# A change to a kernel

A Trainium2 kernel in raw Bass. Each change is traced through the code before it is run; then its result is given, and at the end why.

## The inputs

From the reference program:

~~~python
D_MODEL = 1024
BATCH = 1
SEQ = 1024
DEPTH = 1
ATTN_HEADS = 8
KV_HEADS = 2
HEAD_DIM = 64
ATTN_WIDTH = ATTN_HEADS * HEAD_DIM
KV_WIDTH = KV_HEADS * HEAD_DIM
CONV_CHANNELS = D_MODEL - ATTN_WIDTH
MIX_WIDTH = ATTN_WIDTH + CONV_CHANNELS
IN_WIDTH = ATTN_WIDTH + 2 * KV_WIDTH + 2 * CONV_CHANNELS
CONV_KERNEL = 31
WINDOW = 128
BLOCK = 128
ROPE_THETA = 10000.0
PEER_HEADS = 8
N_KEYS = 128
N_EXPERTS = N_KEYS * N_KEYS
PEER_QDIM = 256
PEER_TOPK = 16
PEER_BLOCK = 128
EPS = 1e-6
NEG = -1e30
kernel_name = "hymba_conformer_swa_peer_block"
_drawn_inputs = setup_inputs
def setup_inputs(seed: int = 0) -> dict:
    key = jax.random.key(seed)
    ks = jax.random.split(key, 20)
    f32 = jnp.float32
    L = DEPTH
    def gain(k, n):
        return (1.0 + 0.02 * jax.random.normal(k, (L, n), f32))
    return {
        "x": jax.random.normal(ks[0], (BATCH, SEQ, D_MODEL), f32),
        "norm_mix_g": gain(ks[1], D_MODEL),
        "w_in": jax.random.normal(ks[2], (L, D_MODEL, IN_WIDTH), f32) * D_MODEL ** -0.5,
        "conv_w": jax.random.normal(ks[3], (L, CONV_KERNEL, CONV_CHANNELS), f32) * CONV_KERNEL ** -0.5,
        "conv_b": 0.02 * jax.random.normal(ks[4], (L, CONV_CHANNELS), f32),
        "conv_ln_g": gain(ks[5], CONV_CHANNELS),
        "conv_ln_b": 0.02 * jax.random.normal(ks[6], (L, CONV_CHANNELS), f32),
        "attn_sinks": 0.5 * jax.random.normal(ks[7], (L, ATTN_HEADS), f32),
        "attn_out_g": gain(ks[8], ATTN_WIDTH),
        "conv_out_g": gain(ks[9], CONV_CHANNELS),
        "w_out": jax.random.normal(ks[10], (L, MIX_WIDTH, D_MODEL), f32) * (0.5 * MIX_WIDTH ** -0.5),
        "norm_ffn_g": gain(ks[11], D_MODEL),
        "peer_w_q": jax.random.normal(ks[12], (L, D_MODEL, PEER_HEADS * PEER_QDIM), f32) * D_MODEL ** -0.5,
        "peer_sub_keys": jax.random.normal(ks[13], (L, PEER_HEADS, 2, N_KEYS, PEER_QDIM // 2), f32) * (PEER_QDIM // 2) ** -0.5,
        "peer_u": jax.random.normal(ks[14], (L, N_EXPERTS, D_MODEL), f32) * D_MODEL ** -0.5,
        "peer_v": jax.random.normal(ks[15], (L, N_EXPERTS, D_MODEL), f32) * 0.5,
        "final_norm_g": (1.0 + 0.02 * jax.random.normal(ks[16], (D_MODEL,), f32)),
    }
def setup_inputs(seed=0):
    import zlib
    import numpy as np
    out = dict(_drawn_inputs(seed))
    spreads = {}
    factors = {'conv_ln_b': 2.792,
     'attn_sinks': 8.0,
     'attn_out_g': 2.986,
     'conv_out_g': 2.864,
     'final_norm_g': 2.86}
    for name, (base, spread) in spreads.items():
        noise = np.random.default_rng([zlib.crc32(name.encode()), seed]).standard_normal(out[name].shape)
        drawn = base * np.exp(spread * noise) if base else spread * noise
        out[name] = __import__('jax').numpy.asarray(drawn.astype(out[name].dtype))
    for name, factor in factors.items():
        out[name] = (out[name] * factor).astype(out[name].dtype)
    return out
~~~

## The kernel

This version passes the check below. Parts that the changes do not touch are left out, as marked.

~~~python
from contextlib import ExitStack
import concourse.bass as bass
from concourse import mybir
P = 128
D = 1024
T = 1024
DK = D // P
NT = T // P
HEADS, KVH, HD = 8, 2, 64
GQ = HEADS // KVH
CONV = 512
CC = CONV // P
# ... lines 13 to 15 left out
NKEY = 128
# ... lines 17 to 20 left out
HALF = T // 2
HT = HALF // P
SUB = 32
HOT = 8
HQ = HOT // 4
BLOCKS = P // HOT
RAW = 4
ROWS = 2
ROWS_CREDIT = ROWS * HQ
BANKS = 2
WIDE = 4
NCAND = WIDE * TOPK + (TOPK - WIDE) * WIDE
STEPS_PICK = 14
PT = 2
PICKED = [4, 0, 5, 6, 7, 1, 2, 3]
TURNED = [p for p in range(NT) if PICKED[p] >= HT]
GC = 4
# ... lines 38 to 50 stand in the diff
CH_GATE = (0, 2, 10, 12)
CH_K, CH_V, CH_Q = 4, 5, 6
NCH = 14
NCH_ALONE = 12
LAST_C = CC - 1
# ... lines 56 to 62 left out
G_END = G_PI + 1
F32 = mybir.dt.float32
F32R = mybir.dt.float32r
U32 = mybir.dt.uint32
BF16 = mybir.dt.bfloat16
# ... lines 68 to 77 stand in the diff
    gates = nc.dram_tensor("gates", (NG, P, HALF // SUB, GC, SUB), F32, kind="Internal").ap()
    hidden = [nc.dram_tensor(f"hidden{p}", (PT * P, PITCH), F32, kind="Internal").ap() for p in range(HT // PT)]
    hidden_items = [h.rearrange("t (e o) -> (t e) o", o=1) for h in hidden]
    x_rows = nc.dram_tensor("x_rows", (2, P, DK, HALF), F32, kind="Internal").ap()
    h_rows = nc.dram_tensor("h_rows", (P, NT, D), F32, kind="Internal").ap()
# ... lines 83 to 85 left out
    def sb(name, shape, dt=F32, where=ctx):
        return where.enter_context(nc.sbuf_tensor(name, shape, dt))
    def at(offset, name, shape, dt=F32):
        with ExitStack() as there:
            if offset:
                there.enter_context(nc.sbuf_tensor(f"below_{name}", [P, offset // 4], F32))
            return there.enter_context(nc.sbuf_tensor(name, shape, dt))
    def sem(name):
        return ctx.enter_context(nc.semaphore(name))
    with ctx:
# ... lines 96 to 99 left out
        acc = sb("acc", [P, NT, D], where=early)
# ... lines 101 to 119 left out
        o_all = acc[:, HT:NT, :].rearrange("p n (e d) -> p (n e) d", e=2)
        HN, MID = 32768, 65536
        wql = at(MID, "wql", [P, 2, DK, P], F32R)
        keys = at(MID + 8192, "keys", [P, HP, NKEY])
        qc = at(MID + 16384, "qc", [P, 2, T])
        swork = at(MID + 24576, "swork", [P, NT, NKEY])
        s16 = at(MID + 28672, "s16", [P, NT, HP, TOPK])
        i16 = at(MID + 36864, "i16", [P, 2, NT, TOPK], U32)
        xh = [at(MID + 40960, "xh0", [P, DK, HALF], F32R), at(MID + 90592, "xh1", [P, DK, HALF], F32R)]
        xl = [at(MID + 57344, "xl0", [P, DK, HALF], F32R), at(MID + 106976, "xl1", [P, DK, HALF], F32R)]
# ... lines 130 to 139 stand in the diff
        selG = at(MID + 6144, "selG", [P, HT, P])
        cand = at(MID + 16384, "cand", [P, PH, NCAND])
        cand2 = at(MID + 19968, "cand2", [P, PH, NCAND])
        best = at(MID + 23552, "best", [P, PH, TOPK])
        bpos = at(MID + 24064, "bpos", [P, PH * TOPK], U32)
        bdig = at(MID + 24576, "bdig", [P, 5, PH * TOPK], U32)
        bdigf = bdig[:, :, :].bitcast(F32)
        ranks = at(MID + 27136, "ranks", [P, 2, PH * TOPK], BF16)
        den = at(MID + 27648, "den", [P, 2, PH])
        idsA = at(MID + 36864, "idsA", [P, HT, P], U32)
        idsE = at(MID + 38912, "idsE", [P, HT, P], U32)
        picks = at(MID + 131552, "picks", [P, 2, PH, TOPK // 2, TOPK, 2], BF16)
        sel3 = at(MID + 139744, "sel3", [P, 3, P])
        idf = at(MID + 2048, "idf", [P, P])
        gbuf = [at(MID + 90592, "gbuf0", [P, NKEY, SUB]), at(16384, "gbuf1", [P, NKEY, SUB])]
        marks = at(MID + 106976, "marks", [P, RAW, 2, HOT // 2, NKEY, 2], BF16)
        hot = at(0, "hot", [P, ROWS, 2, HOT, P])
        vring = [at(MID + offset, f"vring{k}", [P, D]) for k, offset in enumerate(
            (16384, 20480, 24576, 28672, 32768, 74208, 78304, 131552))]
        u_raw = at(HN, "u_raw", [P, 2, D])
        uh = at(HN + 24576, "uh", [P, 2, DK, P], F32R)
        ul = at(MID + 82400, "ul", [P, 2, DK, P], F32R)
        v_raw = at(HN + 8192, "v_raw", [P, VR, D])
        wh = at(MID + 8192, "wh", [P, GC, HALF], F32R)
        hg = at(MID + 135648, "hg", [P, 2, HALF])
        vh = at(MID + 40960, "vh", [P, GC, D], F32R)
        vl = at(MID + 57344, "vl", [P, GC, D], F32R)
        gt = at(HN + 16384, "gt", [P, HALF // SUB, GC, SUB])
        wl = at(MID + 123360, "wl", [P, GC, HALF], F32R)
        fg = at(MID + 90592, "fg", [P, D])
        fjunk = at(HN, "fjunk", [P, D])
        ps = ctx.enter_context(nc.psum_tensor("ps", [P, 8, 512], F32))
# ... lines 172 to 179 left out
        def bank2(b):
            return ps[:, b:b + 2, :].rearrange("p b n -> p (b n)")
        consts_in, rope_in, params_in = sem("consts_in"), sem("rope_in"), sem("params_in")
        xT_in = [sem(f"xT_in{k}") for k in range(DK)]
        x_in = [sem("x_in0"), sem("x_in1")]
        w_in_slot = [sem(f"w_in_slot{k}") for k in range(4)]
        wq_in_slot = [sem(f"wq_in_slot{k}") for k in range(2)]
        wout_in, keys_in = sem("wout_in"), sem("keys_in")
        def sems(names):
            return [sem(n) for n in names.split()]
        pads_ready, sq_ready, sq_used, rms_root, hn_ready = sems("pads_ready sq_ready sq_used rms_root hn_ready")
        proj_ready = sem("proj_ready")
        raw_ready, rot_ready, rope_done, v_copied = sems("raw_ready rot_ready rope_done v_copied")
        gate_out, conv_dve, conv_pool, part_ready, part_out = sems("gate_out conv_dve conv_pool part_ready part_out")
        ln_sum, ln_stat, ln_y, ln_sq, ln_used = sems("ln_sum ln_stat ln_y ln_sq ln_used")
        sc_ready, sm_ready, sc_free, p_ready, pt_ready, pt_copied, o_ready, o_done = sems(
            "sc_ready sm_ready sc_free p_ready pt_ready pt_copied o_ready o_done")
        ao_root, ao_rec, ao_scaled, ao_t, ao_mixed, at_ready, at_added = sems(
            "ao_root ao_rec ao_scaled ao_t ao_mixed at_ready at_added")
# ... lines 199 to 206 stand in the diff
        el_in = [sem("el_in0"), sem("el_in1")]
        act_ready, wA_ready = sems("act_ready wA_ready")
        x_out, x_back = sems("x_out x_back")
        rows_out, rows_in = sem("rows_out"), [sem("rows_in0"), sem("rows_in1")]
        v_got = [sem(f"v_got{k}") for k in range(VS)]
        cb_done, a_done = sems("cb_done a_done")
        hot_eq, hot_plain, hot_scaled, gp_ready, gp_free = sems("hot_eq hot_plain hot_scaled gp_ready gp_free")
        gates_out = [sem("gates_out0"), sem("gates_out1")]
        xh_ready, xl_ready = sem("xh_ready"), sem("xl_ready")
        u_in = [sem(f"u_in{k}") for k in range(2)]
        v_in = [sem(f"v_in{k}") for k in range(GC)]
        g_in = sem("g_in")
        uh_ready, ul_ready, vh_ready, vl_ready = sems("uh_ready ul_ready vh_ready vl_ready")
        hp_ready, gelu_ready, w_ready, wh_ready, wl_ready = sems("hp_ready gelu_ready w_ready wh_ready wl_ready")
        op_ready, op_free = sems("op_ready op_free")
        f_root, f_ready, fg_in = sems("f_root f_ready fg_in")
        f_out = sem("f_out")
# ... lines 224 to 230 left out
        def _(sp):
# ... lines 232 to 241 left out
            sp.dma_start(acc[:, 0:HT, :], x[0:HALF, :].rearrange("(n p) d -> p n d", p=P)).then_inc(x_in[0], 16)
            sp.wait_ge(part_ready, 4)
            sp.dma_start(wide[:, :, :], w_out).then_inc(wout_in, 16)
            sp.wait_ge(ao_t, NT)
            sp.dma_start(acc[:, HT:NT, :], x[HALF:T, :].rearrange("(n p) d -> p n d", p=P)).then_inc(x_in[1], 16)
            def load_wq(m):
# ... lines 248 to 306 stand in the diff
                for c in range(GC):
                    n = g * GC + c
                    if not first or c >= 2:
                        sp.wait_ge(uh_ready, n - 1)
                        sp.wait_ge(ul_ready, n - 1)
                        sp.dma_start(u_raw[:, c % 2, :], uT[g * GC + c]).then_inc(u_in[c % 2], 16)
                    if not first or c >= VR:
                        sp.wait_ge(vh_ready, n - VR + 1)
# ... lines 315 to 326 stand in the diff
            sp.dma_start(fg[:, :], final_g.partition_broadcast(P)).then_inc(fg_in, 16)
            for n in range(NT):
                sp.wait_ge(f_ready, n + 1)
                sp.dma_start(out[n * P:(n + 1) * P, :], acc[:, n, :]).then_inc(f_out, 16)
            sp.wait_ge(f_out, 16 * NT)
        @block.gpsimd
        def _(pool):
# ... lines 334 to 355 left out
            def scale_hot(n):
                i, b = divmod(n, BLOCKS)
                pool.wait_ge(hot_eq, n + 1)
                pool.wait_ge(gp_ready, (n + 1) * HQ)
                gate = selG[:, i, b * HOT:(b + 1) * HOT].rearrange("p (c e) -> p c e", e=2)
                nc.gpsimd.tensor_tensor(hot[:, b % ROWS, 1, :, :].rearrange("p (c e) k -> p c e k", e=2),
                                        marks[:, b % RAW, 1, :, :, :].rearrange("p c k e -> p c e k"),
                                        gate.unsqueeze(3).to_broadcast([P, HOT // 2, 2, NKEY]),
                                        ALU.mult).then_inc(hot_scaled, 1)
            def gather_value(q):
                c, j = divmod(q, PER_GROUP)
                if c >= 2 and j == 0:
                    pool.wait_ge(act_ready, c - 1)
                n, k = divmod(q, P)
                if q % (PT * P) == 0:
                    for slot in range(2 * PT):
                        pool.wait_ge(hst_out[slot], 16 * (NB // 2) * (n // PT + 1))
                nc.gpsimd.indirect_dma_start(
                    out=hsel[:, n, k:k + 1], out_offset=None, in_=hidden_items[n // PT],
                    in_offset=bass.IndirectOffsetOnAxis(ap=idsE[:, n, k:k + 1], axis=0)).then_inc(el_in[c % 2], 16)
            def gather_row(q):
                if q >= VS:
                    pool.wait_ge(cb_done, q - VS + 1)
                n, k = divmod(q, P)
                nc.gpsimd.indirect_dma_start(
                    out=vring[q % VS][:, :], out_offset=None, in_=v_rows,
                    in_offset=bass.IndirectOffsetOnAxis(ap=idsA[:, n, k:k + 1], axis=0)).then_inc(v_got[q % VS], 16)
            pool.sem_inc(hot_scaled, RAW)
            pool.wait_ge(ids_ready, HT)
# ... lines 385 to 403 stand in the diff
            for g in range(NG):
                rows_end = EARLY_ROWS + share(HT * P - EARLY_ROWS, NG - 1, min(g + 1, NG - 1))
                values_end = min(HT * P, early_values + (g + 1) * PER_GROUP)
                while rows < rows_end or values < values_end:
                    if rows < rows_end:
                        gather_row(rows)
                        rows += 1
                    if values < values_end:
                        gather_value(values)
                        values += 1
        @block.scalar
        def _(act):
# ... lines 416 to 423 left out
            def copy_raw(r, blk):
# ... lines 425 to 427 left out
                nc.scalar.copy(tmp[:, r % 2, :], bank2(2 * (blk % 2))).then_inc(raw_ready, 1)
            def gated(c):
                act.wait_ge(proj_ready, CH_GATE[c] + 1)
                nc.scalar.copy(ubuf[:, c, TAPS - 1:], bank2(0)).then_inc(gate_out, 1)
# ... lines 432 to 437 left out
            nc.scalar.copy(vv[:, 1:NT + 1, :].rearrange("p n d -> p (n d)"), bank2(2 * (CH_V % 2))).then_inc(v_copied, 1)
# ... lines 439 to 441 left out
            def copy_part(j):
                act.wait_ge(part_ready, j + 1)
                t0 = j % 2 * HALF
                dst = ubuf[:, LAST_C, TAPS - 1 + t0:TAPS - 1 + t0 + HALF] if j < 2 else hnT[:, 4 + LAST_C, t0:t0 + HALF]
                nc.scalar.copy(dst, ps[:, 7, :]).then_inc(part_out, 1)
# ... lines 447 to 460 left out
            for s in range(NS + 1):
                if s < NS:
                    probs(s)
                if s:
# ... lines 465 to 467 left out
                    nc.scalar.copy(pT[:, :, :].rearrange("p j q -> p (j q)"), bank2(4)).then_inc(pt_copied, 1)
# ... lines 469 to 510 left out
            def split_wq(m):
# ... lines 512 to 514 left out
                nc.scalar.copy(wqh[:, m % 2, :, :], wqbuf[:, m % 2, :, :]).then_inc(wqh_ready, 1)
            def high_x(half, k):
                nc.scalar.copy(xh[half][:, k, :], hnT[:, k, half * HALF:(half + 1) * HALF]).then_inc(xh_ready, 1)
# ... lines 518 to 520 left out
            for n in range(NT):
# ... lines 522 to 525 left out
                nc.scalar.mul(tmp[:, n % 2, :], acc[:, n, :], small[:, 40 + n:41 + n]).then_inc(h_scaled, 1)
# ... lines 527 to 533 left out
            def copy_query(m, half):
                act.wait_ge(q_ready, 2 * m + half + 1)
                if m >= 2:
                    act.wait_ge(ks_ready, 2 * (m - 2) + half + 1)
                nc.scalar.copy(qc[:, m % 2, half * HALF:(half + 1) * HALF], ps[:, 2 * (m % 2) + half, :]).then_inc(q_copied, 1)
            for m in range(HP):
                for half in range(2):
# ... lines 541 to 556 stand in the diff
                    act.wait_ge(hst_out[B % 2 * PT + n], 16 * (B // 2))
                nc.scalar.copy(hst[:, B % 2 * PT + n, :], ps[:, B % 2 * PT + n, :]).then_inc(h1_free, 1)
            def exps(i):
                act.wait_ge(best_ready, i + 1)
                nc.scalar.activation(best[:, :, :], best[:, :, :], ACT.Exp).then_inc(exp_ready, 1)
            def selected(i):
                act.wait_ge(selT_ps, i + 1)
                if i < HT:
                    nc.scalar.copy(selI[:, i, :, :, :], ps[:, 4, 0:2 * P].rearrange("p (d b t) -> p b d t", d=2, b=BLOCKS))
                    nc.scalar.copy(selG[:, i, :], ps[:, 4, 2 * P:3 * P]).then_inc(selT_ready, 1)
            def gather(n):
                i, b = divmod(n, BLOCKS)
                m = n * HOT // SUB
                if b * HOT % SUB == 0 and m >= 2:
                    act.wait_ge(gates_out[m % 2], m // 2 * 16)
                for e in range(HQ):
                    t0 = b * HOT % SUB + e * 4
# ... lines 574 to 632 stand in the diff
                else:
                    act.wait_ge(op_ready, g * 8)
                for c in range(GC):
                    n = g * GC + c
                    act.wait_ge(v_in[c], 16 * (g + 1))
                    nc.scalar.copy(vh[:, c, :], v_raw[:, c % VR, :]).then_inc(vh_ready, 1)
                    act.wait_ge(hp_ready, n + 1)
                    if not first or c >= 2:
                        act.wait_ge(wl_ready, n - 1)
                    nc.scalar.activation(hg[:, c % 2, :], ps[:, c % 2, :], ACT.Gelu).then_inc(gelu_ready, 1)
                    act.wait_ge(w_ready, n + 1)
                    nc.scalar.copy(wh[:, c, :], hg[:, c % 2, :]).then_inc(wh_ready, 1)
                    if c == 1 and g and EARLY_CHUNKS + g - 1 < NG:
                        gelu_values(EARLY_CHUNKS + g - 1)
                    if c < 2:
                        split_u(g, c + 2)
                    elif not last:
                        split_u(g + 1, c - 2)
            def final_squares(n):
                nc.scalar.activation(fjunk[:, :], acc[:, n, :], ACT.Square, accum_out=small[:, n:n + 1])
# ... lines 653 to 656 left out
            group(0, first=True)
# ... lines 658 to 670 left out
        def _(dve):
# ... lines 672 to 756 left out
            def add_attention(n):
                dve.wait_ge(x_in[n // HT], 16)
                dve.wait_ge(at_ready, n + 1)
                nc.vector.tensor_tensor(acc[:, n, :], acc[:, n, :], bank2(4 + 2 * (n % 2)), ALU.add).then_inc(at_added, 1)
# ... lines 761 to 790 left out
            def low_x(half, k):
                dve.wait_ge(xh_ready, half * DK + k + 1)
                nc.vector.tensor_tensor(xl[half][:, k, :], hnT[:, k, half * HALF:(half + 1) * HALF],
                                        xh[half][:, k, :].bitcast(F32), ALU.subtract).then_inc(xl_ready, 1)
            for n in range(NT):
                dve.wait_ge(wo_ready, n + 1)
                nc.vector.tensor_tensor(acc[:, n, :], acc[:, n, :], bank2(2 * (n % 2)), ALU.add).then_inc(h_ready, 1)
# ... lines 798 to 830 left out
            def pick(p, step):
# ... lines 832 to 883 left out
                elif step == 9:
# ... lines 885 to 890 left out
                elif step == 10:
# ... lines 892 to 895 left out
                elif step == 11:
                    dve.drain()
                    if any(t < p for t in TURNED):
                        dve.wait_ge(selT_ps, sum(t < p for t in TURNED))
# ... lines 900 to 902 left out
                elif step in (12, 13):
                    rows = picks[:, :, :, :, :, :].rearrange("p d h c a e -> p (d h c) (a e)")
                    for n in (TOPK, TOPK // 2) if step == 12 else (TOPK // 4, TOPK // 8):
                        dve.drain()
                        to = rows[:, :, 0:n] if n > 2 else sel3[:, 0:2, :].rearrange("p d (c e) -> p (d c) e", e=2)
                        last = nc.vector.tensor_tensor(to, rows[:, :, 0:n], rows[:, :, n:2 * n], ALU.add)
                    if step == 13:
                        last.then_inc(sel_ready, 1)
                        if i < HT:
                            dve.drain()
                            nc.vector.scalar_tensor_tensor(out=idf[:, :], in0=sel3[:, 0, :], scalar=float(NKEY),
                                                           in1=sel3[:, 1, :], op0=ALU.mult, op1=ALU.add)
                            dve.drain()
# ... lines 916 to 924 stand in the diff
                if b == 0:
                    dve.wait_ge(selT_ready, i + 1)
                dve.wait_ge(hot_plain, n + 1)
                dve.wait_ge(hot_scaled, n + 1)
                nc.vector.tensor_tensor(
                    marks[:, b % RAW, :, :, :, :].rearrange("p d c k e -> p (d c) k e"),
                    selI[:, i, b, :, :].rearrange("p d (c e) -> p (d c) e", e=2).unsqueeze(2)
                    .to_broadcast([P, HOT, NKEY, 2]),
                    iota2[:, :, :].unsqueeze(1).to_broadcast([P, HOT, NKEY, 2]), ALU.is_equal).then_inc(hot_eq, 1)
# ... lines 934 to 937 left out
            def low_u(g, c):
                n = g * GC + c
                dve.wait_ge(uh_ready, n + 1)
                nc.vector.tensor_tensor(ul[:, c % 2, :, :].rearrange("p k e -> p (k e)"), u_raw[:, c % 2, :],
                                        uh[:, c % 2, :, :].rearrange("p k e -> p (k e)").bitcast(F32),
# ... lines 943 to 948 stand in the diff
                if q % PER_GROUP == 0:
                    weights(q // PER_GROUP)
                    dve.wait_ge(wA_ready, q // PER_GROUP + 1)
                dve.wait_ge(v_got[q % VS], 16 * (q // VS + 1))
                w = hsel[:, n, k:k + 1]
                if k == 0:
                    if n:
                        dve.wait_ge(a_done, n)
                    nc.vector.tensor_scalar(bank2(6), vring[q % VS][:, :], w, None, ALU.mult).then_inc(cb_done, 1)
                else:
                    dve.wait_ge(cb_done, q)
                    nc.vector.scalar_tensor_tensor(out=bank2(6), in0=vring[q % VS][:, :], scalar=w, in1=bank2(6),
# ... lines 961 to 988 stand in the diff
                def rows(step):
                    for q in range(start + steps[step], start + steps[step + 1]):
                        combine(q)
                for c in range(GC):
                    m = g * GC + c
                    dve.wait_ge(vh_ready, m + 1)
                    nc.vector.tensor_tensor(vl[:, c, :], v_raw[:, c % VR, :], vh[:, c, :].bitcast(F32),
# ... lines 996 to 999 left out
                    nc.vector.tensor_tensor(hg[:, c % 2, :].rearrange("p (s t) -> p s t", t=SUB),
                                            hg[:, c % 2, :].rearrange("p (s t) -> p s t", t=SUB),
                                            gt[:, :, c, :], ALU.mult).then_inc(w_ready, 1)
                    rows(c)
                    dve.wait_ge(wh_ready, m + 1)
                    nc.vector.tensor_tensor(wl[:, c, :], hg[:, c % 2, :], wh[:, c, :].bitcast(F32),
                                            ALU.subtract).then_inc(wl_ready, 1)
                    if c < 2:
                        low_u(g, c + 2)
# ... lines 1009 to 1014 stand in the diff
                    rows(GC + k)
                    if last and k == 5:
                        dve.wait_ge(fg_in, 16)
                        final_tiles(0, HT, 1)
            def final_tiles(n0, n1, roots):
# ... lines 1020 to 1022 left out
                for n in range(n0, n1):
                    nc.vector.scalar_tensor_tensor(out=acc[:, n, :], in0=acc[:, n, :], scalar=small[:, 16 + n:17 + n],
# ... lines 1025 to 1030 left out
        def _(pe):
            mm = nc.tensor.matmul
            pe.wait_ge(consts_in, 16)
            def sum_rows(bank, src, k, n):
                for hb in range(2):
                    last = mm(ps[:, bank + hb, :], ones, src[:, hb * 512:(hb + 1) * 512], start=k == 0, stop=k == n - 1)
# ... lines 1037 to 1040 left out
            def rotate(r):
# ... lines 1042 to 1044 left out
                for hb in range(2):
                    last = mm(ps[:, 4 + hb, :], con[:, C_ROT:C_ROT + P], tmp[:, r % 2, hb * 512:(hb + 1) * 512],
# ... lines 1047 to 1190 left out
            def key_scores(m):
                for half in range(2):
                    pe.wait_ge(q_copied, 2 * m + half + 1)
                    if m >= 2:
                        pe.wait_ge(ks_free, m - 1)
                    for n in range(HT):
                        t0 = half * HALF + n * P
# ... lines 1198 to 1200 left out
            def query(m):
                pe.wait_ge(wqh_ready, m + 1)
                pe.wait_ge(wql_ready, m + 1)
                for half in range(2):
                    if m >= 2:
                        pe.wait_ge(q_copied, 2 * (m - 2) + half + 1)
                    for k in range(DK):
                        if m == 0:
                            pe.wait_ge(xl_ready, half * DK + k + 1)
                        for w, xx in ((wqh, xh[half]), (wqh, xl[half]), (wql, xh[half])):
                            last = mm(ps[:, 2 * (m % 2) + half, :], w[:, m % 2, k, :], xx[:, k, :],
                                      start=k == 0 and xx is xh[half] and w is wqh, stop=k == DK - 1 and w is wql)
# ... lines 1213 to 1218 left out
            def turn_selected(i):
                pe.wait_ge(sel_ready, TURNED[i] + 1)
# ... lines 1221 to 1224 left out
                for d in range(3):
                    last = nc.tensor.transpose(ps[:, 4, d * P:(d + 1) * P], sel3[:, d, :], ident)
                last.then_inc(selT_ps, 1)
            def hot_block(n):
                b = n % BLOCKS
                pe.wait_ge(hot_plain, n + 1 + RAW)
                pe.wait_ge(hot_scaled, n + 1 + RAW)
                for e in range(HQ):
                    pe.wait_ge(gp_free, n * HQ + e + 1)
                    for q in range(4):
# ... lines 1235 to 1267 stand in the diff
                    pe.wait_ge(ul_ready, n + 1)
                    pe.wait_ge(uh_ready, n + 1)
                    if not first or c >= 2:
                        pe.wait_ge(gelu_ready, n - 1)
                    for k in range(DK):
                        for w, xx in ((uh, xh[1]), (uh, xl[1]), (ul, xh[1])):
                            last = mm(ps[:, c % 2, :], w[:, c % 2, k, :], xx[:, k, :],
                                      start=k == 0 and w is uh and xx is xh[1], stop=k == DK - 1 and w is ul)
                    last.then_inc(hp_ready, 1)
                def second(k, cs):
                    tt, dh = k % HT, k // HT
                    for c in cs:
                        for w, v in ((wh, vh), (wh, vl), (wl, vh)):
                            last = mm(ps[:, 2 + k % 4, :], w[:, c, tt * P:(tt + 1) * P], v[:, c, dh * 512:(dh + 1) * 512],
                                      start=c == 0 and w is wh and v is vh, stop=c == GC - 1 and w is wl)
                    return last
                pe.wait_ge(wl_ready, g * GC + GC - 1)
                for k in range(2):
                    if not first:
                        pe.wait_ge(op_free, g * 8 + k - 3)
                    second(k, range(GC - 1))
                pe.wait_ge(wl_ready, g * GC + GC)
                for k in range(2):
                    second(k, [GC - 1]).then_inc(op_ready, 1)
                for k in range(2, 8):
                    if not first or k >= 4:
                        pe.wait_ge(op_free, g * 8 + k - 3)
                    second(k, range(GC)).then_inc(op_ready, 1)
            pe.wait_ge(h1_free, 2 * NB * PT)
            pe.wait_ge(gp_free, HT * BLOCKS * HQ + BANKS)
# ... lines 1298 to 1303 left out
def constants():
# ... lines 1305 to 1309 left out
    half = HD // 2
    for m in range(P):
        first = m % HD < half
# ... lines 1313 to 1322 left out
def kernel(**inputs):
# ... lines 1324 to 1327 left out
    def rows(m):
# ... lines 1329 to 1339 left out
    uT = a["peer_u"][0].reshape(NKEY, P, DK, P).transpose(0, 3, 2, 1).reshape(NKEY, P, D)
    uX = a["peer_u"][0].reshape(NB, WIDTH, DK, P).transpose(0, 3, 2, 1)
# ... lines 1342 to 1360 left out
~~~

## The check

Each version is built for the chip and then run in the instruction-level simulator with its race detector on. The run must end, and the outputs must be finite and agree with the reference within bounds. A version can fail by a data race, a semaphore race, a deadlock, NaN or inf, wrong values, a read of memory that it has not written, or a refusal by the build. The simulator fills memory that was never written with NaN and refuses most reads of bytes that still belong to an earlier tile.

## Change 1, to the kernel above

~~~diff
--- before.py
+++ after.py
@@ -38,13 +38,14 @@
 NG = NKEY // GC
 NB = NKEY // 4
 WIDTH = 4 * P
-KH = DK // 2
+KQ = 2
+QB = DK // KQ
 PITCH = NKEY * P
-HALVES = 2 * NB
+QUARTERS = QB * NB
 HOT_SPAN = 3
 EARLY_ROWS = 96
 EARLY_CHUNKS = 8
-ROWS_FROM = 12
+ROWS_FROM = 24
 VS = 8
 VR = 2
 PER_GROUP = P // (NG // HT)
@@ -68,10 +69,10 @@
 ALU = mybir.AluOpType
 ACT = mybir.ActivationFunctionType
 AX = mybir.AxisListType
-def picks_done(hb):
-    return min(NT * STEPS_PICK, NT * STEPS_PICK * (hb + 1) // HALVES)
-def half_of_step(k):
-    return next(hb for hb in range(HALVES) if picks_done(hb) > k)
+def picks_done(qb):
+    return min(NT * STEPS_PICK, NT * STEPS_PICK * (qb + 1) // QUARTERS)
+def quarter_of_step(k):
+    return next(qb for qb in range(QUARTERS) if picks_done(qb) > k)
 def share(total, parts, n):
     return total * n // parts
 def decoder_block(nc, x, xT, w_in, w_out, w_q, keysT, uT, uX, v_tab, consts, params, final_g, out):
@@ -130,10 +131,12 @@
         i16p = at(MID + 74208, "i16p", [P, NT, HP, TOPK, 2], BF16)
         wqbuf = at(MID + 123360, "wqbuf", [P, 2, DK, P])
         wqh = at(MID + 131552, "wqh", [P, 2, DK, P], F32R)
-        xraw = at(HN, "xraw", [P, 2, KH, WIDTH])
+        xraw = at(HN, "xraw", [P, QB, KQ, WIDTH])
         hst = at(HN + 16384, "hst", [P, 2 * PT, WIDTH])
-        hx = [at(HN + 24576, "hx0", [P, KH, WIDTH], F32R), at(MID + 8192, "hx1", [P, KH, WIDTH], F32R)]
-        lx = [at(MID + 82400, "lx0", [P, KH, WIDTH], F32R), at(MID + 123360, "lx1", [P, KH, WIDTH], F32R)]
+        hx = [at(offset, f"hx{r}", [P, KQ, WIDTH], F32R)
+              for r, offset in enumerate((HN + 24576, HN + 28672, MID + 8192, MID + 12288))]
+        lx = [at(MID + offset, f"lx{r}", [P, KQ, WIDTH], F32R)
+              for r, offset in enumerate((82400, 86496, 123360, 127456))]
         gA = at(MID, "gA", [P, HT, P])
         hsel = at(MID + 2048, "hsel", [P, HT, P])
         selI = at(MID + 4096, "selI", [P, HT, BLOCKS, 2, HOT], BF16)
@@ -199,8 +202,8 @@
         wo_ready, h_ready, h_root, h_rec, h_scaled, h_t, hnT_ready = sems(
             "wo_ready h_ready h_root h_rec h_scaled h_t hnT_ready")
         q_ready, q_copied, ks_ready, ks_free, wqh_ready, wql_ready = sems("q_ready q_copied ks_ready ks_free wqh_ready wql_ready")
-        xraw_in = [sem("xraw_in0"), sem("xraw_in1")]
-        hx_ready, lx_ready, x_half, h1_ready, h1_free = sems("hx_ready lx_ready x_half h1_ready h1_free")
+        xraw_in = [sem(f"xraw_in{r}") for r in range(QB)]
+        hx_ready, lx_ready, x_used, h1_ready, h1_free = sems("hx_ready lx_ready x_used h1_ready h1_free")
         hst_out = [sem(f"hst_out{n}") for n in range(2 * PT)]
         best_ready, exp_ready, sel_ready, selT_ps, selT_ready = sems("best_ready exp_ready sel_ready selT_ps selT_ready")
         ids_ready = sem("ids_ready")
@@ -248,59 +251,53 @@
                 if m >= 2:
                     sp.wait_ge(wql_ready, m - 1)
                 sp.dma_start(wqbuf[:, m % 2, :, :], w_q[m]).then_inc(wq_in_slot[m % 2], 16)
-            def load_x(H):
-                if H >= 2:
-                    sp.wait_ge(lx_ready, H - 1)
+            def load_x(Q):
+                if Q >= QB:
+                    sp.wait_ge(lx_ready, Q - QB + 1)
                 else:
                     sp.wait_ge(xl_ready, 2 * DK)
-                hb = H % HALVES
-                sp.dma_start(xraw[:, H % 2, :, :],
-                             uX[hb // 2, :, hb % 2 * KH:(hb % 2 + 1) * KH, :]).then_inc(xraw_in[H % 2], 16)
+                b, r = divmod(Q % QUARTERS, QB)
+                sp.dma_start(xraw[:, r, :, :], uX[b, :, r * KQ:(r + 1) * KQ, :]).then_inc(xraw_in[r], 16)
             def store_hidden(B):
                 b = B % NB
                 for n in range(PT):
                     sp.wait_ge(h1_free, B * PT + n + 1)
                     sp.dma_start(hidden[B // NB][n * P:(n + 1) * P, b * WIDTH:(b + 1) * WIDTH],
                                  hst[:, B % 2 * PT + n, :]).then_inc(hst_out[B % 2 * PT + n], 16)
-            def write_gates(m):
-                sp.wait_ge(gp_free, (m + 1) * (SUB // 4) + BANKS)
-                sp.dma_start(gates[:, :, m, :, :].rearrange("g p c t -> p g (c t)"),
-                             gbuf[m % 2][:, :, :].rearrange("p (g c) t -> p g (c t)", c=GC)).then_inc(gates_out[m % 2], 16)
             load_wq(0)
             load_wq(1)
             sp.wait_ge(wo_ready, NT)
             sp.dma_start(keys[:, :, :], keysT).then_inc(keys_in, 16)
             load_wq(2)
-            load_x(0)
-            load_x(1)
+            for Q in range(QB):
+                load_x(Q)
             for m in range(3, HP):
                 load_wq(m)
             sp.wait_ge(h_scaled, NT)
             sp.dma_start(h_rows[:, :, :], acc[:, :, :]).then_inc(rows_out, 16)
+            for Q in range(QB, QB + 3):
+                load_x(Q)
             for B in range(2 * NB):
-                for H in (2 * B + 2, 2 * B + 3):
-                    if H < 2 * HALVES:
-                        load_x(H)
+                for Q in range(QB * (B + 1) + 3, min(QB * (B + 2) + 3, 2 * QUARTERS)):
+                    load_x(Q)
                 if B == 1:
                     sp.dma_start(x_rows[0], xh[1][:, :, :].bitcast(F32)).then_inc(x_out, 16)
                     sp.dma_start(x_rows[1], xl[1][:, :, :].bitcast(F32)).then_inc(x_out, 16)
+                if B == 2 * NB - 1:
+                    for c in range(2):
+                        sp.wait_ge(lx_ready, 2 * QUARTERS - QB + c + 1)
+                        sp.dma_start(u_raw[:, c, :], uT[c]).then_inc(u_in[c], 16)
                 store_hidden(B)
-                for m in range(HALF // SUB):
-                    if NB + (HOT_SPAN * SUB // HOT * (m + 1) - 1) // DK + 1 == B:
-                        write_gates(m)
                 if B == NB + HOT_SPAN * HT * BLOCKS // DK + 1:
                     for b in range(2):
                         sp.wait_ge(gates_out[b], 16 * (HALF // SUB // 2))
-                    sp.wait_ge(gp_ready, HT * BLOCKS * HQ + ROWS_CREDIT)
-                    for half in (1, 0):
-                        sp.dma_start(acc[:, half * HT:(half + 1) * HT, :],
-                                     h_rows[:, half * HT:(half + 1) * HT, :]).then_inc(rows_in[half], 16)
                     sp.wait_ge(hot_scaled, HT * BLOCKS + RAW)
                     sp.dma_start(xh[1][:, :, :].bitcast(F32), x_rows[0]).then_inc(x_back, 16)
                     sp.dma_start(xl[1][:, :, :].bitcast(F32), x_rows[1]).then_inc(x_back, 16)
-            for c in range(2):
-                sp.wait_ge(lx_ready, 2 * HALVES)
-                sp.dma_start(u_raw[:, c, :], uT[c]).then_inc(u_in[c], 16)
+                    sp.wait_ge(gp_ready, HT * BLOCKS * HQ + ROWS_CREDIT)
+            def load_rows(half):
+                sp.dma_start(acc[:, half * HT:(half + 1) * HT, :],
+                             h_rows[:, half * HT:(half + 1) * HT, :]).then_inc(rows_in[half], 16)
             def load_gates(g):
                 sp.dma_start(gt[:, :, :, :], gates[g]).then_inc(g_in, 16)
             def load_group(g, first=False):
@@ -315,12 +312,17 @@
                         sp.wait_ge(vl_ready, n - VR + 1)
                     sp.dma_start(v_raw[:, c % VR, :], v_tab[g * GC + c]).then_inc(v_in[c], 16)
                     if c == (0 if first else 1):
-                        if not first:
+                        if first:
+                            for n in range(2 * PT):
+                                sp.wait_ge(hst_out[n], 16 * NB)
+                        else:
                             sp.wait_ge(w_ready, g * GC)
                         load_gates(g)
-            for n in range(2 * PT):
-                sp.wait_ge(hst_out[n], 16 * NB)
+            for c in range(VR):
+                sp.wait_ge(lx_ready, 2 * QUARTERS - VR + c + 1)
             load_group(0, first=True)
+            load_rows(1)
+            load_rows(0)
             for g in range(1, NG):
                 load_group(g)
             sp.wait_ge(hp_ready, NKEY)
@@ -385,19 +387,19 @@
             pool.wait_ge(sel_ready, NT)
             early_values = EARLY_CHUNKS * PER_GROUP
             values = rows = 0
-            for hb in range(HALVES):
+            for qb in range(QUARTERS):
                 for n in range(HT * BLOCKS):
-                    if (HOT_SPAN * n + 2) // KH == hb:
+                    if (HOT_SPAN * n + 2) // KQ == qb:
                         scale_hot(n)
-                todo = values + (4 if hb < 8 else 2)
+                todo = values + (2 if qb < 16 else 1)
                 while values < min(todo, early_values):
                     gather_value(values)
                     values += 1
                 todo = 0
-                if hb >= ROWS_FROM:
-                    todo = VS + share(EARLY_ROWS, HALVES - ROWS_FROM, hb - ROWS_FROM + 1)
-                elif hb >= ROWS_FROM - VS // 2:
-                    todo = rows + 2
+                if qb >= ROWS_FROM:
+                    todo = VS + share(EARLY_ROWS, QUARTERS - ROWS_FROM, qb - ROWS_FROM + 1)
+                elif qb >= ROWS_FROM - VS:
+                    todo = rows + 1
                 while rows < min(todo, EARLY_ROWS):
                     gather_row(rows)
                     rows += 1
@@ -541,16 +543,16 @@
                     copy_query(m, half)
                 if m + 2 < HP:
                     split_wq(m + 2)
-            def high_u(H):
-                B = H // 2
-                act.wait_ge(xraw_in[H % 2], 16 * (B + 1))
-                if H == 1:
+            def high_u(Q):
+                B, r = divmod(Q, QB)
+                act.wait_ge(xraw_in[r], 16 * (B + 1))
+                if Q == 2:
                     act.wait_ge(ks_ready, 2 * HP)
-                elif H >= 2 and H % 2:
+                elif B and r == QB - 1:
                     act.wait_ge(h1_ready, B * PT)
-                elif H >= 2:
-                    act.wait_ge(x_half, B)
-                nc.scalar.copy(hx[H % 2][:, :, :], xraw[:, H % 2, :, :]).then_inc(hx_ready, 1)
+                elif B:
+                    act.wait_ge(x_used, (B - 1) * (QB - 1) + r + 1)
+                nc.scalar.copy(hx[r][:, :, :], xraw[:, r, :, :]).then_inc(hx_ready, 1)
             def evict(B, n):
                 act.wait_ge(h1_ready, B * PT + n + 1)
                 if B >= 2:
@@ -574,59 +576,64 @@
                     act.wait_ge(gp_ready, n * HQ + e + 1 + ROWS_CREDIT)
                     nc.scalar.copy(gbuf[m % 2][:, :, t0:t0 + 4].rearrange("p i t -> p t i"),
                                    ps[:, 4 + e, :].rearrange("p (t i) -> p t i", t=4)).then_inc(gp_free, 1)
+                if (b + 1) * HOT % SUB == 0:
+                    act.wait_ge(gp_free, (n + 1) * HQ + BANKS)
+                    act.dma_start(gates[:, :, m, :, :].rearrange("g p c t -> p g (c t)"),
+                                  gbuf[m % 2][:, :, :].rearrange("p (g c) t -> p g (c t)", c=GC)).then_inc(gates_out[m % 2], 16)
             def plain(i, b):
                 n = i * BLOCKS + b
                 act.wait_ge(hot_eq, n + 1)
                 act.wait_ge(gp_ready, (n + 1) * HQ)
                 nc.scalar.copy(hot[:, b % ROWS, 0, :, :].rearrange("p (c e) k -> p c e k", e=2),
                                marks[:, b % RAW, 0, :, :, :].rearrange("p c k e -> p c e k")).then_inc(hot_plain, 1)
-            def split_half(H):
-                if H < 2 * HALVES:
-                    high_u(H)
+            def split_quarter(Q):
+                if Q < 2 * QUARTERS:
+                    high_u(Q)
                     for p in range(NT):
-                        if half_of_step(p * STEPS_PICK + 6) == H - 1:
+                        if quarter_of_step(p * STEPS_PICK + 6) == Q - 1:
                             exps(p)
             def gelu_values(c):
                 act.wait_ge(el_in[c % 2], 16 * PER_GROUP * (c // 2 + 1))
                 hs = flat(hsel)[:, c * PER_GROUP:(c + 1) * PER_GROUP]
                 nc.scalar.activation(hs, hs, ACT.Gelu).then_inc(act_ready, 1)
-            split_half(0)
-            split_half(1)
-            for H in range(HALVES):
-                if H % 2:
+            for Q in range(QB):
+                split_quarter(Q)
+            for Q in range(QUARTERS):
+                if Q % QB == QB - 1:
                     for n in range(PT):
-                        evict(H // 2, n)
-                if H == HALVES - 1:
+                        evict(Q // QB, n)
+                if Q == QUARTERS - 1:
                     act.sem_inc(gp_free, BANKS)
                     act.sem_inc(hot_plain, RAW)
                     act.wait_ge(rows_out, 16)
-                split_half(H + 2)
+                split_quarter(Q + QB)
                 for i in range(HT):
-                    if half_of_step((TURNED[i] + 1) * STEPS_PICK - 1) == H:
+                    if quarter_of_step((TURNED[i] + 1) * STEPS_PICK - 1) == Q:
                         selected(i)
             for n in range(ROWS):
                 plain(*divmod(n, BLOCKS))
-            for hb in range(HALVES):
-                H = HALVES + hb
-                for kk in range(KH):
-                    n, r = divmod(hb * KH + kk, HOT_SPAN)
+            def split_u(g, c):
+                act.wait_ge(u_in[c % 2], 16 * (g * (GC // 2) + c // 2 + 1))
+                nc.scalar.copy(uh[:, c % 2, :, :].rearrange("p k e -> p (k e)"), u_raw[:, c % 2, :]).then_inc(uh_ready, 1)
+            for qb in range(QUARTERS):
+                Q = QUARTERS + qb
+                for kk in range(KQ):
+                    n, r = divmod(qb * KQ + kk, HOT_SPAN)
                     if r == HOT_SPAN - 1 and n < HT * BLOCKS:
                         gather(n)
                         if n + ROWS < HT * BLOCKS:
                             plain(*divmod(n + ROWS, BLOCKS))
-                if H % 2:
+                if qb == QUARTERS - 1:
+                    for c in range(2):
+                        act.wait_ge(x_used, (2 * NB - 1) * (QB - 1) + c + 1)
+                        split_u(0, c)
+                if Q % QB == QB - 1:
                     for n in range(PT):
-                        evict(H // 2, n)
-                split_half(H + 2)
+                        evict(Q // QB, n)
+                split_quarter(Q + QB)
                 for c in range(EARLY_CHUNKS):
-                    if (6 + 4 * c if c < 2 else 2 + 8 * c) == hb:
+                    if (12 + 8 * c if c < 2 else 4 + 16 * c) == qb:
                         gelu_values(c)
-            def split_u(g, c):
-                act.wait_ge(u_in[c % 2], 16 * (g * (GC // 2) + c // 2 + 1))
-                nc.scalar.copy(uh[:, c % 2, :, :].rearrange("p k e -> p (k e)"), u_raw[:, c % 2, :]).then_inc(uh_ready, 1)
-            act.wait_ge(x_half, 2 * NB)
-            split_u(0, 0)
-            split_u(0, 1)
             def group(g, first=False, last=False):
                 if first:
                     act.wait_ge(h1_ready, 2 * NB * PT)
@@ -916,9 +923,10 @@
                             nc.vector.tensor_copy(idsA[:, i, :], idf[:, :])
                             nc.vector.tensor_scalar(idsE[:, i, :], idf[:, :], par[:, G_PI:G_PI + 1], float(i % PT * P * PITCH),
                                                     ALU.add, ALU.add).then_inc(ids_ready, 1)
-            def low_wide(hb):
-                dve.wait_ge(hx_ready, hb + 1)
-                nc.vector.tensor_tensor(lx[hb % 2][:, :, :], xraw[:, hb % 2, :, :], hx[hb % 2][:, :, :].bitcast(F32),
+            def low_wide(Q):
+                r = Q % QB
+                dve.wait_ge(hx_ready, Q + 1)
+                nc.vector.tensor_tensor(lx[r][:, :, :], xraw[:, r, :, :], hx[r][:, :, :].bitcast(F32),
                                         ALU.subtract).then_inc(lx_ready, 1)
             def mark(i, b):
                 n = i * BLOCKS + b
@@ -943,6 +951,8 @@
                                         ALU.subtract).then_inc(ul_ready, 1)
             def finish(n):
                 dve.wait_ge(cb_done, (n + 1) * P)
+                if n == 0:
+                    dve.wait_ge(rows_in[0], 16)
                 nc.vector.tensor_tensor(acc[:, n, :], acc[:, n, :], bank2(6), ALU.add).then_inc(a_done, 1)
             def combine(q):
                 n, k = divmod(q, P)
@@ -961,28 +971,26 @@
                                                    op0=ALU.mult, op1=ALU.add).then_inc(cb_done, 1)
                 if k == P - 1:
                     finish(n)
-            for H in range(HALVES):
-                low_wide(H)
-                for k in range(picks_done(H - 1) if H else 0, picks_done(H)):
+            for Q in range(QUARTERS):
+                low_wide(Q)
+                for k in range(picks_done(Q - 1) if Q else 0, picks_done(Q)):
                     pick(*divmod(k, STEPS_PICK))
             dve.drain()
             dve.wait_ge(x_out, 32)
             marked = 0
-            for hb in range(HALVES):
-                low_wide(HALVES + hb)
-                while marked < min(HT * BLOCKS, KH * (hb + 1) // HOT_SPAN + 1):
+            for qb in range(QUARTERS):
+                low_wide(QUARTERS + qb)
+                while marked < min(HT * BLOCKS, KQ * (qb + 1) // HOT_SPAN + 1):
                     mark(*divmod(marked, BLOCKS))
                     marked += 1
-                if hb >= ROWS_FROM:
-                    for q in range(share(EARLY_ROWS, HALVES - ROWS_FROM, hb - ROWS_FROM),
-                                   share(EARLY_ROWS, HALVES - ROWS_FROM, hb - ROWS_FROM + 1)):
+                if qb >= ROWS_FROM:
+                    for q in range(share(EARLY_ROWS, QUARTERS - ROWS_FROM, qb - ROWS_FROM),
+                                   share(EARLY_ROWS, QUARTERS - ROWS_FROM, qb - ROWS_FROM + 1)):
                         combine(q)
-            dve.wait_ge(x_half, 2 * NB)
-            low_u(0, 0)
-            low_u(0, 1)
+            for c in range(2):
+                dve.wait_ge(x_used, (2 * NB - 1) * (QB - 1) + c + 1)
+                low_u(0, c)
             dve.wait_ge(h1_ready, 2 * NB * PT)
-            for half in range(2):
-                dve.wait_ge(rows_in[half], 16)
             def group(g, last=False):
                 start, end = (EARLY_ROWS + share(HT * P - EARLY_ROWS, NG - 1, min(n, NG - 1)) for n in (g, g + 1))
                 steps = [share(end - start, GC + 8, n) for n in range(GC + 9)]
@@ -1009,6 +1017,8 @@
                     elif not last:
                         low_u(g + 1, c - 2)
                 for k in range(8):
+                    if g == 0 and k == 0:
+                        dve.wait_ge(rows_in[1], 16)
                     dve.wait_ge(op_ready, g * 8 + k + 1)
                     dst = acc[:, HT + k % HT, (k // HT) * 512:(k // HT + 1) * 512]
                     nc.vector.tensor_tensor(dst, dst, ps[:, 2 + k % 4, :], ALU.add).then_inc(op_free, 1)
@@ -1235,33 +1245,33 @@
                         last = mm(ps[:, 4 + e, q * P:(q + 1) * P], hot[:, b % ROWS, 1, e * 4 + q, :],
                                   hot[:, b % ROWS, 0, e * 4 + q, :], start=True, stop=True)
                     last.then_inc(gp_ready, 1)
-            def hidden_half(H):
-                B = H // 2
-                pe.wait_ge(lx_ready, H + 1)
-                for kk in range(KH):
-                    k = H % 2 * KH + kk
+            def hidden_quarter(Q):
+                B, quarter = divmod(Q, QB)
+                pe.wait_ge(lx_ready, Q + 1)
+                for kk in range(KQ):
+                    k = quarter * KQ + kk
                     for n in range(PT):
-                        t0 = (H // HALVES * PT + n) * P
+                        t0 = (Q // QUARTERS * PT + n) * P
                         if k == 0 and B >= 2:
                             pe.wait_ge(h1_free, (B - 2) * PT + n + 1)
                         for w, u in ((xh[0], hx), (xh[0], lx), (xl[0], hx)):
-                            last = mm(ps[:, B % 2 * PT + n, :], w[:, k, t0:t0 + P], u[H % 2][:, kk, :],
+                            last = mm(ps[:, B % 2 * PT + n, :], w[:, k, t0:t0 + P], u[quarter][:, kk, :],
                                       start=k == 0 and w is xh[0] and u is hx, stop=k == DK - 1 and w is xl[0])
                         if k == DK - 1:
                             last.then_inc(h1_ready, 1)
-                    if k == KH - 1:
-                        last.then_inc(x_half, 1)
-                    hot, r = divmod((H - HALVES) * KH + kk, HOT_SPAN)
+                    if kk == KQ - 1 and quarter < QB - 1:
+                        last.then_inc(x_used, 1)
+                    hot, r = divmod((Q - QUARTERS) * KQ + kk, HOT_SPAN)
                     if 0 <= hot < HT * BLOCKS and r == HOT_SPAN - 1:
                         hot_block(hot)
-            for H in range(HALVES):
-                hidden_half(H)
+            for Q in range(QUARTERS):
+                hidden_quarter(Q)
                 for i in range(HT):
-                    if half_of_step((TURNED[i] + 1) * STEPS_PICK - 1) == H:
+                    if quarter_of_step((TURNED[i] + 1) * STEPS_PICK - 1) == Q:
                         turn_selected(i)
             pe.sem_inc(gp_ready, ROWS_CREDIT)
-            for H in range(HALVES, 2 * HALVES):
-                hidden_half(H)
+            for Q in range(QUARTERS, 2 * QUARTERS):
+                hidden_quarter(Q)
             def group(g, first=False):
                 for c in range(GC):
                     n = g * GC + c
~~~

### Trace

1. Hunks, in order.
 - Constants: `KH`/`HALVES` become `KQ`=2, `QB`=4, `QUARTERS`=128. `ROWS_FROM` becomes 24.
 - Helpers: `picks_done` and `quarter_of_step`.
 - Buffers: `xraw` has 4 slots of 4096 B; `hx` and `lx` have four 4096 B tiles each.
 - Semaphores: four `xraw_in`; `x_half` becomes `x_used`.
 - SP: loads by quarter, early `u_raw`, no `write_gates`, `load_rows` after `load_group(0)`, new waits before `v_raw`.
 - Pool: pacing of value and row gathers.
 - Act: `high_u`, gates DMA, `split_u` inside the loop.
 - DVE: `low_wide`, later `rows_in` waits, `low_u` behind `x_used`.
 - PE: `hidden_quarter`.

2. Space. `xraw` is 4·2·512·4 = 16384 B, as 2·4·512·4 was. `hx0`, `hx1` fill HN+24576 to HN+32768; `hx2`, `hx3` fill MID+8192 to +16384; the `lx` tiles fill 82400 to 90592 and 123360 to 131552. These are the old spans exactly. The printed semaphores come to roughly 140, below the 256 on the core, of which some are reserved.

3. First fill. Does `hx2` overwrite `keys` (MID+8192)? `if Q == 2: act.wait_ge(ks_ready, 2 * HP)` precedes the copy, and Q=3 follows it on Act. `lx2` over `wqbuf` waits `hx_ready` 3, hence the same key scores. `hx0`/`hx1` over `hnT` follow `xraw_in`, whose loads waited `xl_ready` 16. Closed.

4. Ring in steady state. `load_x(Q)` waits `lx_ready` Q-3, so quarter Q-4 was subtracted, and its `hx` copy came before that. For Q=9: slot 1, `lx_ready` 6 means quarters 0..5. `xraw_in[1]` for B=2 needs 48, with one load in flight per semaphore. Copy 9 waits `x_used` (2-1)·3+1+1 = 5: three from block 0 and quarters 0, 1 of block 1. Quarter 3 of the previous block is covered by `h1_ready` B·2. PE increments `x_used` only when `quarter < QB - 1`, so the two increments never share a matmul. `lx` reuse is ordered through `hx_ready`.

5. Can SP and Act lock? At step B, SP loads up to 4B+10, needing `lx` 4B+6. Act writes `hx` 4B+6 at iteration 4B+2, before `evict(B)`. `evict(B)` needs store B-2, already issued by SP. At B=0 the chain is load 10, lx 6, hx 6, `x_used` 3, PE quarter 2; none needs store 0. The preload of 4..6 needs only lx 0..2.

6. Picks. 112 steps over 128 quarters give at most one per quarter. Step 6 of pick 0 needs 112(q+1)//128 > 6, so q=7. `exps(0)` runs in `split_quarter(8)` at Act iteration 4, and DVE quarter 7 needs `hx` 7, made at iteration 3. `selected(i)` at Q waits PE's turn after `hidden_quarter(Q)`, which needs only quarter Q. The last step 111 lies below `picks_done(127)` = 112. No cycle.

7. Gates on Act. At n=3, `(b + 1) * HOT % SUB == 0`, m=0, and Act waits `gp_free` 4·2+2 = 10, which means eight copies plus the credit. The DMA therefore reads finished `gbuf[0]`. At m=2 the copies wait `gates_out[0]` 16. With the last, m=15 at n=63, both counts come to 128, which SP waits for at B = 32+24+1 = 57. A DMA from ACT is HWDGE per the Trainium skill on DMA. Last gather: `qb * KQ + kk` = 191, qb=95, Q=223, block 55; earlier than 57.

8. The moved `gp_ready` wait at B=57: `x_back` now starts before it. Does the write to `xl[1]` hit `marks` still read by `plain`? `gates_out` 128 implies gather 63 copied, hence PE hot block 63, which waited `hot_plain` 63+1+4. Every `plain` is finished; `hot_scaled` 68 covers Pool. `gbuf0` under `xh[1]` is covered by `gates_out`. Closed.

9. Hot pipeline. Pool scales n in quarter (3n+2)//2, where PE's block n falls. DVE at qb marks below 2(qb+1)//3+1; mark n reuses a slot needing scale n-4, about four quarters earlier. `plain(n+2)` follows `gather(n)`. Credits of 4 keep these ahead.

10. Values and rows. Pool has 32 values by qb 15 and 128 by qb 111. Chunk 0 is ready at qb 7, `gelu_values(0)` at 12; chunk 1 at 15 and 20; chunk 7 at 111 and 116. Chunk 2 starts at qb 16 and needs `act_ready` 1 (qb 12); chunk 7 at 96 needs chunk 5's gelu at 84. Eight rows are fetched over qb 16..23, then row demand equals DVE's `share` in the same quarter plus 8. DVE first combines at qb 25; row 80 falls near qb 111 and needs chunk 5's gelu at 84. No wait looks forward.

11. End of ring. `u_raw` slot c lies on `xraw` quarter c; SP waits `lx_ready` 256-4+c+1 = 253+c, so quarter 252+c is consumed. `v_raw` slots lie on quarters 2, 3 and wait 255, 256. `uh` slot c lies on `hx[c]`: Act waits 63·3+c+1, PE's use of that quarter in block 63. `ul` slot c lies on `lx[c]` and takes the same wait on DVE. Act sits before `evict(63)` awaiting `u_in`; SP reaches B=63 after store 62, whose evict was at Q=251. `hx` 255 was also made in iteration 251. No cycle.

12. Later aliases. `wh` over `hx2/3` and `wl` over `lx2/3` come after `h1_ready` 128 on Act and DVE. `gt` over `hst` waits `hst_out` 16·32 = 512 in `load_group(0)`.

13. `load_rows`. The halves lie over `hot` and `gbuf1` (0 and 16384); SP passed `gp_ready` 132 and both `gates_out` counts at B=57. Could a reader come early? Half 1 is first read at `if g == 0 and k == 0: dve.wait_ge(rows_in[1], 16)`. Half 0 is read in `finish(0)` at q=127; group 0 ends at 96+13 = 109, and the wait stands in `finish`. Could SP be held in `load_group(0)` by DVE waiting for rows? Its last waits are `uh_ready`, `ul_ready`, `vh_ready` and `vl_ready` of 2, all before DVE's k loop.

14. Names. `split_u` is defined before its first call, and `m` in `gather` is local. No printed line still uses `HALVES`, `KH` or `x_half`. Lines 1298 to 1303, with any `x_back` wait, are left out and untouched.

15. Nothing found fails. The riskiest new access is the early `u_raw`/`uh` reuse in the still-running ring, closed by `sp.wait_ge(lx_ready, 2 * QUARTERS - QB + c + 1)` and the `x_used` waits. What remains is an unseen line or a subtle ordering view of the detector. The forecast is a pass.

Verdict before the run: it passes the check (chance of passing: 83 in 100).

### Result

The version passed the check. It also gave the right result on a Trainium2 chip.

## Why change 1 passed

A near version deadlocked:

~~~text
DeadlockException: Deadlock detected!
simulate(): machine quiescent with 7 timeline(s) still parked — deadlock:
  Core 0: SP waits for ACT, ACT waits for SP.
  The program has branches, so an instruction said to be still to come may never run.
  Core 0: SP is stuck at I-899 (DMACopy, kernel.py:265): h1_free (Sem177) is 126 and must be >= 127. ACT I-7970 (TensorCopy, kernel.py:559) would add 1, but comes 4 instructions after I-7964, where ACT is stuck; 1 more instruction would add to it.
[cut]
~~~

From that version to this one:

~~~diff
--- before.py
+++ after.py
@@ -284,4 +284,8 @@
                     sp.dma_start(x_rows[0], xh[1][:, :, :].bitcast(F32)).then_inc(x_out, 16)
                     sp.dma_start(x_rows[1], xl[1][:, :, :].bitcast(F32)).then_inc(x_out, 16)
+                if B == 2 * NB - 1:
+                    for c in range(2):
+                        sp.wait_ge(lx_ready, 2 * QUARTERS - QB + c + 1)
+                        sp.dma_start(u_raw[:, c, :], uT[c]).then_inc(u_in[c], 16)
                 store_hidden(B)
                 if B == NB + HOT_SPAN * HT * BLOCKS // DK + 1:
@@ -292,7 +296,4 @@
                     sp.dma_start(xl[1][:, :, :].bitcast(F32), x_rows[1]).then_inc(x_back, 16)
                     sp.wait_ge(gp_ready, HT * BLOCKS * HQ + ROWS_CREDIT)
-            for c in range(2):
-                sp.wait_ge(lx_ready, 2 * QUARTERS - QB + c + 1)
-                sp.dma_start(u_raw[:, c, :], uT[c]).then_inc(u_in[c], 16)
             def load_rows(half):
                 sp.dma_start(acc[:, half * HT:(half + 1) * HT, :],
~~~

It could most easily have broken where Act now calls `split_u(0, c)` at `qb == QUARTERS - 1`, ahead of `evict(63, n)`. That call waits for `u_in[c % 2]`, which only SP's `u_raw` DMAs raise.

In this version SP issues them under `if B == 2 * NB - 1`, before `store_hidden(B)`. Their guard, `lx_ready` at least 253 and 254, needs quarters 252 and 253. Act made those `hx` tiles in iterations 248 and 249, so nothing depends on the last evict.

The near version issues the same DMAs after the whole loop, hence after `store_hidden(63)`. SP there needs 63·2+0+1 = 127 on `h1_free`, exactly the message's "126 and must be >= 127". The ACT TensorCopy I-7970 that would add 1 comes after I-7964, where ACT is stuck. I-7964 is likely the first `split_u`; the part of the message printed here does not name its semaphore. SP waits for ACT and ACT for SP.

The deciding rule comes from the code: each queue runs in program order, so an increment placed behind a wait that depends on it never comes. The passing kernel before the change was safe because its `split_u(0, 0)` stood after the loop with every evict. The version also gave the right result on a Trainium2 chip.

The trace in hindsight. Step 11 decided it: it placed Act before `evict(63)` awaiting `u_in`, and showed SP reaching B=63 after store 62, whose evict falls at Q=251. The near version's message shows that very cycle once the loads move behind the last store.



Step 3 rested partly on left-out lines (the place of `hnT`, the increments of `ks_ready`), as did step 10 (the body of `weights`) and step 14 (any `x_back` wait on PE). The pass in the simulator and the right result on the chip settle, for this version, the doubts about the lines left out.

To carry over. When work that waits for a DMA is moved ahead of a loop's last increment on one queue, check that the queue issuing that DMA does not first wait for that increment.
